# FFN up-projection and conv/SiLU stage: pair-wide tiles, a 512-column product for the gate half, and resized scratch tags

A Trainium2 kernel in Tile, reviewed for correctness before it was run.

## The reference

~~~python
import jax, jax.numpy as jnp
from jax import lax
import numpy as np
D_MODEL = 1024
BATCH = 1
SEQ = 256
DEPTH = 2
HEAD_DIM = 64
SWA_Q_HEADS = 8
SWA_KV_HEADS = 2
SWA_WINDOW = 128
SB_HEADS = 8
SB_Q_BLOCK = 128
MOBA_HEADS = 8
MOBA_BLOCK = 256
MOBA_TOPK = 3
MOBA_Q_CHUNK = 16
BRANCH_WIDTH = 512
N_BRANCHES = 3
D_FF = 2816
CONV_WIDTH = 3
ROPE_THETA = 10000.0
RMS_EPS = 1e-6
IN_SIZES = (
    SWA_Q_HEADS * HEAD_DIM, SWA_KV_HEADS * HEAD_DIM, SWA_KV_HEADS * HEAD_DIM,
    SB_HEADS * HEAD_DIM, SB_HEADS * HEAD_DIM, SB_HEADS * HEAD_DIM,
    MOBA_HEADS * HEAD_DIM, MOBA_HEADS * HEAD_DIM, MOBA_HEADS * HEAD_DIM,
    N_BRANCHES * D_MODEL,
)
D_IN = sum(IN_SIZES)
kernel_name = "hybrid_gated_swa_stickbreak_moba_block"
def rmsnorm(x, g):
    xf = x.astype(jnp.float32)
    y = xf * lax.rsqrt(jnp.mean(xf * xf, axis=-1, keepdims=True) + RMS_EPS)
    return (y * g.astype(jnp.float32)).astype(x.dtype)
def rope_tables(seq):
    inv = ROPE_THETA ** (-jnp.arange(0, HEAD_DIM, 2, dtype=jnp.float32) / HEAD_DIM)
    ang = jnp.arange(seq, dtype=jnp.float32)[:, None] * inv[None, :]
    return jnp.cos(ang), jnp.sin(ang)
def apply_rope(x, cos, sin):
    x1, x2 = jnp.split(x.astype(jnp.float32), 2, axis=-1)
    c = cos[None, :, None, :]
    s = sin[None, :, None, :]
    return jnp.concatenate([x1 * c - x2 * s, x2 * c + x1 * s], axis=-1).astype(x.dtype)
def swa_sink_attention(q, k, v, sinks):
    B, S = q.shape[0], q.shape[1]
    W = SWA_WINDOW
    nblk = S // W
    G = SWA_Q_HEADS // SWA_KV_HEADS
    scale = HEAD_DIM ** -0.5
    qb = q.reshape(B, nblk, W, SWA_KV_HEADS, G, HEAD_DIM)
    kb = k.reshape(B, nblk, W, SWA_KV_HEADS, HEAD_DIM)
    vb = v.reshape(B, nblk, W, SWA_KV_HEADS, HEAD_DIM)
    pad = ((0, 0), (1, 0), (0, 0), (0, 0), (0, 0))
    kk = jnp.concatenate([jnp.pad(kb, pad)[:, :-1], kb], axis=2)
    vv = jnp.concatenate([jnp.pad(vb, pad)[:, :-1], vb], axis=2)
    scores = jnp.einsum('bnqhgd,bnkhd->bnhgqk', qb, kk).astype(jnp.float32) * scale
    qpos = jnp.arange(W)[:, None] + W
    kpos = jnp.arange(2 * W)[None, :]
    diff = qpos - kpos
    band = (diff >= 0) & (diff < W)
    blk = jnp.arange(nblk)[:, None, None]
    valid = band[None] & ((blk * W + kpos[None] - W) >= 0)
    scores = jnp.where(valid[None, :, None, None], scores, -jnp.inf)
    sink = sinks.astype(jnp.float32).reshape(SWA_KV_HEADS, G)[None, None, :, :, None, None]
    sink = jnp.broadcast_to(sink, scores.shape[:-1] + (1,))
    probs = jax.nn.softmax(jnp.concatenate([scores, sink], axis=-1), axis=-1)[..., :-1]
    out = jnp.einsum('bnhgqk,bnkhd->bnqhgd', probs.astype(v.dtype), vv)
    return out.reshape(B, S, SWA_Q_HEADS * HEAD_DIM)
def stick_breaking_attention(q, k, v):
    B, S, H, dh = q.shape
    nblk = S // SB_Q_BLOCK
    scale = dh ** -0.5
    q_blocks = q.reshape(B, nblk, SB_Q_BLOCK, H, dh).transpose(1, 0, 2, 3, 4)
    kpos = jnp.arange(S)
    def block(args):
        q_blk, i = args
        z = jnp.einsum('bqhd,bkhd->bhqk', q_blk, k).astype(jnp.float32) * scale
        qpos = i * SB_Q_BLOCK + jnp.arange(SB_Q_BLOCK)
        past = kpos[None, :] < qpos[:, None]
        log_beta = jax.nn.log_sigmoid(z)
        log_one_minus = jnp.where(past, jax.nn.log_sigmoid(-z), 0.0)
        remain = lax.cumsum(log_one_minus, axis=3, reverse=True) - log_one_minus
        w = jnp.where(past, jnp.exp(log_beta + remain), 0.0)
        return jnp.einsum('bhqk,bkhd->bqhd', w.astype(v.dtype), v)
    out = lax.map(block, (q_blocks, jnp.arange(nblk)))
    return out.transpose(1, 0, 2, 3, 4).reshape(B, S, H * dh)
def moba_attention(q, k, v):
    B, S, H, dh = q.shape
    nb = -(-S // MOBA_BLOCK)
    pad = nb * MOBA_BLOCK - S
    ksel = min(MOBA_TOPK, nb)
    scale = dh ** -0.5
    kp = jnp.pad(k, ((0, 0), (0, pad), (0, 0), (0, 0)))
    vp = jnp.pad(v, ((0, 0), (0, pad), (0, 0), (0, 0)))
    kb = kp.reshape(B, nb, MOBA_BLOCK, H, dh)
    vb = vp.reshape(B, nb, MOBA_BLOCK, H, dh)
    k_mean = jnp.mean(kb.astype(jnp.float32), axis=2)
    gate = jnp.einsum('bshd,bnhd->bhsn', q.astype(jnp.float32), k_mean)
    q_blk = jnp.arange(S) // MOBA_BLOCK
    past_blk = jnp.arange(nb)[None, :] < q_blk[:, None]
    gate = jnp.where(past_blk[None, None], gate, -jnp.inf)
    _, sel = lax.top_k(gate, ksel)
    sel_valid = sel < q_blk[None, None, :, None]
    C = MOBA_Q_CHUNK
    nchunk = S // C
    q_c = q.reshape(B, nchunk, C, H, dh).transpose(1, 0, 2, 3, 4)
    sel_c = sel.reshape(B, H, nchunk, C, ksel).transpose(2, 0, 1, 3, 4)
    valid_c = sel_valid.reshape(B, H, nchunk, C, ksel).transpose(2, 0, 1, 3, 4)
    kb_h = kb.transpose(0, 3, 1, 2, 4)
    vb_h = vb.transpose(0, 3, 1, 2, 4)
    gather = jax.vmap(jax.vmap(lambda blocks, idx: blocks[idx]))
    def chunk(args):
        q_blk, sel_blk, valid_blk, i = args
        t0 = i * C
        qpos = t0 + jnp.arange(C)
        own_start = (t0 // MOBA_BLOCK) * MOBA_BLOCK
        k_own = lax.dynamic_slice_in_dim(kp, own_start, MOBA_BLOCK, axis=1)
        v_own = lax.dynamic_slice_in_dim(vp, own_start, MOBA_BLOCK, axis=1)
        k_sel = gather(kb_h, sel_blk)
        v_sel = gather(vb_h, sel_blk)
        s_sel = jnp.einsum('bqhd,bhqnkd->bhqnk', q_blk, k_sel).astype(jnp.float32) * scale
        s_sel = jnp.where(valid_blk[..., None], s_sel, -jnp.inf).reshape(B, H, C, ksel * MOBA_BLOCK)
        s_own = jnp.einsum('bqhd,bkhd->bhqk', q_blk, k_own).astype(jnp.float32) * scale
        kpos_own = own_start + jnp.arange(MOBA_BLOCK)
        s_own = jnp.where(kpos_own[None, :] <= qpos[:, None], s_own, -jnp.inf)
        p = jax.nn.softmax(jnp.concatenate([s_sel, s_own], axis=-1), axis=-1)
        p_sel = p[..., :ksel * MOBA_BLOCK].reshape(B, H, C, ksel, MOBA_BLOCK).astype(v.dtype)
        p_own = p[..., ksel * MOBA_BLOCK:].astype(v.dtype)
        return (jnp.einsum('bhqnk,bhqnkd->bqhd', p_sel, v_sel)
                + jnp.einsum('bhqk,bkhd->bqhd', p_own, v_own))
    out = lax.map(chunk, (q_c, sel_c, valid_c, jnp.arange(nchunk)))
    return out.transpose(1, 0, 2, 3, 4).reshape(B, S, H * dh)
def causal_depthwise_conv(u, w, b):
    S = u.shape[1]
    up = jnp.pad(u, ((0, 0), (CONV_WIDTH - 1, 0), (0, 0)))
    out = b
    for tap in range(CONV_WIDTH):
        out = out + w[tap] * up[:, tap:tap + S]
    return out
def hybrid_layer(x, cos, sin, norm_mix, w_in, b_gate, sinks, w_branch, w_out,
                 norm_ffn, w_up, conv_w, conv_b, w_down):
    B, S, _ = x.shape
    h = rmsnorm(x, norm_mix)
    proj = h @ w_in
    points = np.cumsum(IN_SIZES)[:-1].tolist()
    qa, ka, va, qb, kb, vb, qc, kc, vc, gates = jnp.split(proj, points, axis=-1)
    heads = lambda t, n: t.reshape(B, S, n, HEAD_DIM)
    o_a = swa_sink_attention(apply_rope(heads(qa, SWA_Q_HEADS), cos, sin),
                             apply_rope(heads(ka, SWA_KV_HEADS), cos, sin),
                             heads(va, SWA_KV_HEADS), sinks)
    o_b = stick_breaking_attention(heads(qb, SB_HEADS), heads(kb, SB_HEADS), heads(vb, SB_HEADS))
    o_c = moba_attention(apply_rope(heads(qc, MOBA_HEADS), cos, sin),
                         apply_rope(heads(kc, MOBA_HEADS), cos, sin),
                         heads(vc, MOBA_HEADS))
    g = jax.nn.sigmoid(gates.reshape(B, S, N_BRANCHES, D_MODEL) + b_gate.reshape(N_BRANCHES, D_MODEL))
    merged = (g[:, :, 0] * (o_a @ w_branch[0])
              + g[:, :, 1] * (o_b @ w_branch[1])
              + g[:, :, 2] * (o_c @ w_branch[2]))
    x = x + merged @ w_out
    h = rmsnorm(x, norm_ffn)
    u = causal_depthwise_conv(h @ w_up, conv_w, conv_b)
    u_a, u_v = jnp.split(u, 2, axis=-1)
    return x + (jax.nn.silu(u_a) * u_v) @ w_down
def setup_inputs(seed: int = 0) -> dict:
    key = jax.random.key(seed)
    ks = jax.random.split(key, 13)
    f32 = jnp.float32
    nrm = lambda k, shape, s: jax.random.normal(k, shape, f32) * s
    return {
        "x": nrm(ks[0], (BATCH, SEQ, D_MODEL), 1.0),
        "norm_mix": 1.0 + nrm(ks[1], (DEPTH, D_MODEL), 0.02),
        "w_in": nrm(ks[2], (DEPTH, D_MODEL, D_IN), D_MODEL ** -0.5),
        "b_gate": nrm(ks[3], (DEPTH, N_BRANCHES * D_MODEL), 0.1),
        "sinks": nrm(ks[4], (DEPTH, SWA_Q_HEADS), 0.5),
        "w_branch": nrm(ks[5], (DEPTH, N_BRANCHES, BRANCH_WIDTH, D_MODEL), BRANCH_WIDTH ** -0.5),
        "w_out": nrm(ks[6], (DEPTH, D_MODEL, D_MODEL), D_MODEL ** -0.5),
        "norm_ffn": 1.0 + nrm(ks[7], (DEPTH, D_MODEL), 0.02),
        "w_up": nrm(ks[8], (DEPTH, D_MODEL, 2 * D_FF), D_MODEL ** -0.5),
        "conv_w": nrm(ks[9], (DEPTH, CONV_WIDTH, 2 * D_FF), CONV_WIDTH ** -0.5),
        "conv_b": nrm(ks[10], (DEPTH, 2 * D_FF), 0.01),
        "w_down": nrm(ks[11], (DEPTH, D_FF, D_MODEL), D_FF ** -0.5),
        "norm_final": 1.0 + nrm(ks[12], (D_MODEL,), 0.02),
    }
def reference(x, norm_mix, w_in, b_gate, sinks, w_branch, w_out, norm_ffn,
              w_up, conv_w, conv_b, w_down, norm_final):
    cos, sin = rope_tables(x.shape[1])
    for layer in range(DEPTH):
        x = hybrid_layer(x, cos, sin, norm_mix[layer], w_in[layer], b_gate[layer],
                         sinks[layer], w_branch[layer], w_out[layer], norm_ffn[layer],
                         w_up[layer], conv_w[layer], conv_b[layer], w_down[layer])
    return rmsnorm(x, norm_final)
_drawn_inputs = setup_inputs
def setup_inputs(seed=0):
    import zlib
    import numpy as np
    out = dict(_drawn_inputs(seed))
    spreads = {}
    factors = {'norm_mix': 3.702, 'sinks': 6.339, 'norm_ffn': 2.819, 'conv_b': 5.614, 'norm_final': 2.893}
    for name, (base, spread) in spreads.items():
        noise = np.random.default_rng([zlib.crc32(name.encode()), seed]).standard_normal(out[name].shape)
        drawn = base * np.exp(spread * noise) if base else spread * noise
        out[name] = __import__('jax').numpy.asarray(drawn.astype(out[name].dtype))
    for name, factor in factors.items():
        out[name] = (out[name] * factor).astype(out[name].dtype)
    return out
~~~

## The kernel before

This version passed the check below.

~~~python
from contextlib import ExitStack, nullcontext
import numpy as np
import concourse.bass as bass
import concourse.tile as tile
from concourse import mybir
from concourse._compat import with_exitstack
F32 = mybir.dt.float32
F32R = mybir.dt.float32r
BF = mybir.dt.bfloat16
AF = mybir.ActivationFunctionType
OP = mybir.AluOpType
AX = mybir.AxisListType
DEPTH = 2
D = 1024
S = 256
KT = 8
FF = 2816
NF = FF // 128
EPS = 1e-6
NEG = -1e30
CB = {"cq": 2304, "ck": 2816, "cv": 3328, "bq": 768, "bk": 1280, "bv": 1792, "aq": 0, "akv": 512}
BRANCHES = (1, 2, 0)
N_PIECE = 2 * 5 + 4 + 1 + 12 + 6 + 4 + 22 + 11
NORM = (5.0, 3.8, 1.4, 2.4)
ROT = (8.0, 4.0)
STICK = (4.0, 8.0, 2.0, 3.0, 10.0)
SOFT = (5.0, 3.0, 1.6, 1.5)
WARM = 10
def _halves(n):
    return np.concatenate([np.arange(0, n, 2), np.arange(1, n, 2)])
def _a(w, c, n=512):
    w, c = w[:, c : c + n][:, _halves(n)], 0
    return [w[512 * i : 512 * i + 512, c : c + n].reshape(4, 128, n).transpose(1, 0, 2).reshape(128, 4 * n) for i in range(2)]
def _b(w, c):
    return w[:, c : c + 256].reshape(8, 128, 2, 128).transpose(1, 2, 0, 3).reshape(128, 2048)
def _pack(w_in, w_branch, w_out, w_up, w_down):
    out = np.empty((DEPTH, N_PIECE, 128, 2048), np.float32)
    order = [0, 4, 1, 5, 2, 6, 3, 7]
    for l in range(DEPTH):
        wi = np.asarray(w_in[l])
        ps = []
        ps += _a(wi, CB["bv"])
        for n in ("bq", "bk"):
            ps += [_b(wi, CB[n]), _b(wi, CB[n] + 256)]
        for n in ("cq", "ck", "cv"):
            ps += _a(wi, CB[n])
        aq = wi[:, :512].reshape(D, 8, 64)[:, order].reshape(D, 512)
        ps += _a(aq, 0)
        p0, p1 = _a(wi, CB["akv"], 256)
        ps.append(np.concatenate([p0, p1], axis=1))
        for h in range(2):
            for i in BRANCHES:
                for c in range(2):
                    ps.append(_b(wi, 3840 + i * D + h * 512 + c * 256))
                wb = np.asarray(w_branch[l, i])[:, h * 512 : h * 512 + 512]
                if i == 0:
                    wb = wb.reshape(8, 64, 512)[order].reshape(512, 512)
                ps.append(wb.reshape(4, 128, 4, 128).transpose(1, 2, 0, 3).reshape(128, 2048))
        for i in range(4):
            ps.append(_b(np.asarray(w_out[l]), 256 * i))
        wu = np.asarray(w_up[l])
        for i in range(11):
            ps += [_b(wu, 256 * i), _b(wu, FF + 256 * i)]
        wd = np.asarray(w_down[l])
        if l < DEPTH - 1:
            wd = wd.reshape(NF, 128, KT, 128).transpose(1, 2, 0, 3).reshape(128, KT * NF * 128)
        else:
            wd = wd.reshape(NF * 128, 2, 512)[:, :, _halves(512)]
            wd = wd.reshape(NF, 128, D).transpose(1, 0, 2).reshape(128, NF * D)
        for i in range(11):
            ps.append(wd[:, 2048 * i : 2048 * i + 2048])
        assert len(ps) == N_PIECE
        for i, p in enumerate(ps):
            out[l, i] = p
    return out
def _constants():
    inv = np.float32(10000.0) ** (-np.arange(0, 64, 2, dtype=np.float32) / np.float32(64))
    ang = np.arange(S, dtype=np.float32)[:, None] * inv[None, :].astype(np.float32)
    c, s = np.cos(ang).astype(np.float32), np.sin(ang).astype(np.float32)
    cc, ss = np.concatenate([c, c], 1), np.concatenate([-s, s], 1)
    rope = np.stack([cc * np.float32(0.125), ss * np.float32(0.125), cc, ss], 1)
    rope = rope.reshape(2, 128, 4, 64).transpose(1, 0, 2, 3).reshape(128, 512).astype(np.float32)
    i = np.arange(128)
    causal = np.where(i[None, :] <= i[:, None], 0.0, NEG)
    window = np.where(i[None, :] > i[:, None], 0.0, NEG)
    strict_t = np.where(i[:, None] < i[None, :], 0.0, NEG)
    zero = np.zeros((128, 128))
    masks = np.concatenate([strict_t, zero, causal, window, causal], 1).astype(np.float32)
    fc = np.concatenate([np.eye(128), -(i[:, None] >= i[None, :]).astype(np.float32), -np.ones((128, 128))], 1).astype(np.float32)
    return rope, masks, fc
@with_exitstack
def trunk(ctx: ExitStack, tc: tile.TileContext, x, wpack, vecs, sinks, gain_out, rope, masks, fc, out):
    nc = tc.nc
    cp = ctx.enter_context(tc.tile_pool(name="cp", bufs=1))
    rawp = ctx.enter_context(tc.tile_pool(name="rawp", bufs=4))
    wp = ctx.enter_context(tc.tile_pool(name="wp", bufs=6))
    xp = ctx.enter_context(tc.tile_pool(name="xp", bufs=1))
    np_ = ctx.enter_context(tc.tile_pool(name="np", bufs=1))
    bp = ctx.enter_context(tc.tile_pool(name="bp", bufs=14))
    tp = ctx.enter_context(tc.tile_pool(name="tp", bufs=2))
    sp_ = ctx.enter_context(tc.tile_pool(name="sp", bufs=2))
    pm = ctx.enter_context(tc.tile_pool(name="pm", bufs=4, space=bass.MemoryType.PSUM))
    pa = ctx.enter_context(tc.tile_pool(name="pa", bufs=4, space=bass.MemoryType.PSUM))
    f3 = lambda a, n=S: a.rearrange("p (k n) -> p k n", n=n)
    def mm(n=512):
        t = pm.tile([128, 512], F32, name="mm", tag="mm")
        return t
    def at():
        return pa.tile([128, 512], F32, name="at", tag="at")
    def blk(dt=F32):
        return bp.tile([128, 1024], dt, name="blk", tag="blk")
    def blk2():
        return blk(F32R).rearrange("p (k h j i) -> p k h j i", k=2, h=2, j=2)
    def parts(mov, k):
        return mov[k // 2][:, k % 2] if isinstance(mov, list) else mov[:, k]
    def turns(v):
        return (v if len(v.shape) == 3 else v.rearrange("p (h i) -> p h i", h=2)).rearrange("p h i -> p i h")
    def unturn(v):
        return v.rearrange("p (i h) -> p h i", h=2) if len(v.shape) == 2 else v.rearrange("p a (i h) -> p a h i", h=2)
    def halves(v):
        return v.rearrange("p (h i) -> p h i", h=2) if len(v.shape) == 2 else v.rearrange("p a (h i) -> p a h i", h=2)
    def half(n=512):
        t = tp.tile([128, 512], F32, name="half", tag="half", bufs=5)
        return t[:, :n]
    def quarter():
        return tp.tile([128, S], F32, name="quarter", tag="quarter", bufs=8)
    clock, tasks, held = [0.0], [], [0]
    def matmul(out, lhsT, rhs, **kw):
        n = 1
        for k in rhs.shape[1:]:
            n *= k
        clock[0] += n / 2400 * (4 if lhsT.dtype == F32 else 1)
        return nc.tensor.matmul(out, lhsT, rhs, **kw)
    def transpose(out, in_):
        clock[0] += 0.11
        nc.tensor.transpose(out, in_, ident)
    def spawn(gen):
        tasks.append([0.0, gen])
        return tasks[-1]
    def resume(task):
        try:
            task[0] = next(task[1]) + clock[0]
        except StopIteration as e:
            tasks.remove(task)
            task[1] = None
    def tick():
        for task in list(tasks):
            if clock[0] >= task[0]:
                resume(task)
                break
    def finish(*ts):
        for task in ts:
            while task[1] is not None:
                resume(task)
    nc.scalar.preload_act_table_set("natural_log_exp_and_others")
    NG = 2 * DEPTH * KT
    gx = xp.tile([128, NG + KT * S], F32, name="gx")
    xT = gx[:, NG:].rearrange("p (k n) -> p k n", k=KT)
    first = [rawp.tile([128, 2048], F32, name="raw", tag="raw") for _ in range(2)]
    for q, a, b in ((nc.scalar, 0, 1), (nc.scalar, 1, 2), (nc.gpsimd, 2, 4), (nc.gpsimd, 4, 6), (nc.gpsimd, 6, 8)):
        c = slice(NG + a * S if a else 0, NG + b * S)
        q.dma_start(gx[:, c], x[:, c])
    for i, a, b in ((0, 0, 1), (0, 1, 2), (0, 2, 4), (1, 0, 2), (1, 2, 4)):
        c = slice(a * 512, b * 512)
        nc.sync.dma_start(first[i][:, c], wpack[0, i, :, c])
    still = cp.tile([128, 512], BF, name="still")
    nc.vector.memset(still, 0.0)
    idle = at()
    for i in range(WARM):
        nc.tensor.matmul(idle, still[:, :128], still, start=True, stop=True)
    fct = cp.tile([128, 384], F32, name="fct")
    nc.sync.dma_start(fct, fc)
    ident = fct[:, 0:128]
    vec = cp.tile([128, DEPTH * 200], F32, name="vec")
    mkt = cp.tile([128, 5, 128], F32, name="mkt")
    rot = cp.tile([128, 2, 4, 64], F32, name="rot")
    sk = cp.tile([128, DEPTH * 8], F32, name="sk")
    def late_constants():
        nc.sync.dma_start(mkt, masks.rearrange("p (m n) -> p m n", m=5))
        nc.sync.dma_start(rot, rope.rearrange("p (t k d) -> p t k d", t=2, k=4))
        nc.sync.dma_start(vec, vecs)
        nc.sync.dma_start(sk, bass.AP(tensor=sinks.tensor, offset=sinks.offset, ap=[[0, 128], [1, DEPTH * 8]]))
    mhalf = cp.tile([128, 1], F32, name="mhalf")
    nc.vector.memset(mhalf, -0.5)
    ones = cp.tile([128, 1], F32, name="ones")
    nc.vector.memset(ones, 1.0)
    nU = cp.tile([128, 256], F32R, name="nU")
    power = sp_.tile([128, 2], F32, name="rn", tag="rn")
    nc.gpsimd.memset(power, 1.0)
    nc.gpsimd.tensor_tensor(power, power, mhalf.to_broadcast([128, 2]), OP.pow)
    def col(l, j):
        return vec[:, l * 200 + j : l * 200 + j + 1]
    def gain(i, k):
        return gx[:, i * KT + k : i * KT + k + 1]
    def new_cut():
        return [wp.tile([128, 1024], F32R, name=n, tag=n) for n in ("whi", "wlo")]
    def weights(l, i, n=1024):
        r = rawp.tile([128, 2048], F32, name="raw", tag="raw")
        nc.sync.dma_start(r, wpack[l, i])
        w = [new_cut() for _ in range(2)]
        for a in range(0, 2048, n):
            hi, lo = (q[:, a % 1024 : a % 1024 + n] for q in w[a // 1024])
            split(hi, lo, r[:, a : a + n])
        return lambda a, n: [q[:, a % 1024 : a % 1024 + n] for q in w[a // 1024]]
    def split(hi, lo, src):
        a = nc.scalar.activation(hi, src, AF.Copy)
        return a, nc.vector.tensor_tensor(lo, src, hi.bitcast(F32), OP.subtract)
    def grow(st, gi, k, ps, squares=True):
        xk = xT[:, k, :]
        if ps is not None:
            for c in range(0, ps.shape[-1], S):
                nc.vector.tensor_tensor(halves(xk), unturn(ps[:, c : c + S]), halves(xk), OP.add)
        if k == 0:
            st["h"] = np_.tile([128, KT, 2, 2, 128], F32R, name="xg", tag="xg")
        hi, lo = (st["h"][:, k, :, j, :] for j in range(2))
        xk = (halves, unturn)[gi % 2](xk)
        a = nc.scalar.activation(hi, xk, AF.Copy, scale=gain(gi, k))
        b = nc.vector.scalar_tensor_tensor(lo, xk, gain(gi, k), hi.bitcast(F32), op0=OP.mult, op1=OP.subtract)
        if squares:
            square(st, k)
        return a, b
    def square(st, k):
        if k == 0:
            st["sum"] = np_.tile([128, S], F32, name="ssum", tag="ssum")
            nc.scalar.activation(st["sum"], xT[:, k, :], AF.Square)
        else:
            sq = quarter()
            nc.scalar.activation(sq, xT[:, k, :], AF.Square)
            nc.vector.tensor_tensor(st["sum"], st["sum"], sq, OP.add)
    def scales(st):
        p = at()
        for t in range(2):
            nc.tensor.matmul(p[:, t : t + 1], st["sum"][:, t * 128 : t * 128 + 128], ones, start=True, stop=True,
                             skip_group_check=True)
        v = sp_.tile([128, 2], F32, name="var", tag="var")
        nc.vector.tensor_scalar(v, p[:, 0:2], 1.0 / D, EPS, op0=OP.mult, op1=OP.add)
        rn = sp_.tile([128, 2], F32, name="rn", tag="rn")
        nc.gpsimd.tensor_tensor(rn, v, mhalf.to_broadcast([128, 2]), OP.pow)
        return rn
    def spread(rn):
        p = at()
        for t in range(2):
            nc.tensor.matmul(p[:, t * 128 : t * 128 + 128], rn[:, t : t + 1].to_broadcast([128, 128]), ident, start=True,
                             stop=True, skip_group_check=True)
        rb = np_.tile([128, S], F32, name="rb", tag="rb")
        nc.vector.tensor_copy(rb, p[:, :S])
        return rb
    def norm_scales(st, wait, gap=NORM[2]):
        yield wait
        st["col"] = scales(st)
        yield gap
        st["row"] = spread(st["col"])
    def scaled(gi, rb):
        h = np_.tile([128, KT, 2, 2, 128], F32R, name="hs", tag="hs")
        order = (halves, unturn)[gi % 2]
        rp = order(rb)
        for c in range(4):
            n = half().rearrange("p (k h i) -> p k h i", k=2, h=2)
            d = slice(2 * c, 2 * c + 2)
            if c == 3:
                nc.gpsimd.tensor_tensor(n, order(xT[:, d, :]), rp.unsqueeze(1).to_broadcast([128, 2, 2, 128]), OP.mult)
                for k in range(2 * c, 2 * c + 2):
                    hi, lo = (h[:, k, :, j, :] for j in range(2))
                    nc.scalar.activation(hi, n[:, k % 2], AF.Copy, scale=gain(gi, k))
                    nc.vector.scalar_tensor_tensor(lo, n[:, k % 2], gain(gi, k), hi.bitcast(F32), op0=OP.mult, op1=OP.subtract)
                continue
            for k in range(2):
                nc.vector.scalar_tensor_tensor(n[:, k], order(xT[:, 2 * c + k, :]), gain(gi, 2 * c + k), rp, op0=OP.mult, op1=OP.mult)
            split(h[:, d, :, 0, :], h[:, d, :, 1, :], n)
        return h
    def three(ps, lh, ll, rh, rl, first, last):
        ps, rh, rl = ps.rearrange("p (i h) -> p i h", h=2), turns(rh), turns(rl)
        matmul(ps, lh, rh, start=first, stop=False)
        matmul(ps, lh, rl, start=False, stop=False)
        matmul(ps, ll, rh, start=False, stop=last)
        tick()
    def two(ps, lh, ll, v, first, last):
        both = v.rearrange("p h j i -> p (j i) h")
        matmul(f3(ps, 2), lh, both, start=first, stop=False)
        matmul(f3(ps[:, :S], 2), ll, turns(v[:, :, 0, :]), start=False, stop=last)
        tick()
    def product(ps, lh, ll, v, first, last):
        if ps.shape[-1] == 2 * S:
            two(ps, lh, ll, v, first, last)
        else:
            three(ps, lh, ll, v[:, :, 0, :], v[:, :, 1, :], first, last)
    def gemm_a(l, i, act, n=512):
        ws = [weights(l, i)] + ([weights(l, i + 1)] if n == 512 else [])
        per = 2048 // n
        ps = [mm(), mm()]
        for t, k in [(t, k) for k in range(8) for t in range(2)]:
            wh, wl = ws[k // per](k % per * n, n)
            three(ps[t][:, :n], act[:, k, t, 0, :], act[:, k, t, 1, :], wh, wl, k == 0, k == 7)
        return ps
    def gemm_b(w, f, mov, ps, nk=8, ks=None):
        for k in ks or range(nk):
            product(ps, *w((f * nk + k) * 128, 128), parts(mov, k), k == 0, k == nk - 1)
    def rotary(dst, ps, t, nh, kind):
        v = ps.rearrange("p (h d) -> p h d", d=64)
        a, b = dst, half(nh * 64)
        av, bv = (q.rearrange("p (h d) -> p h d", d=64) for q in (a, b))
        co = rot[:, t, kind : kind + 1, :].to_broadcast([128, nh, 64])
        nc.vector.tensor_tensor(av, v, co, OP.mult)
        for s in range(2):
            si = rot[:, t, kind + 1 : kind + 2, s * 32 : s * 32 + 32].to_broadcast([128, nh, 32])
            nc.vector.tensor_tensor(bv[:, :, s * 32 : s * 32 + 32], v[:, :, 32 - s * 32 : 64 - s * 32], si, OP.mult)
        nc.vector.tensor_tensor(dst, a, b, OP.add)
    def rotated(dst, ps, nh, kind):
        n = nh // 2
        gs = [half(nh * 64) for _ in range(2)]
        for t, g in enumerate(gs):
            rotary(g, ps[t][:, : nh * 64], t, nh, kind)
        yield ROT[0]
        for t, g in enumerate(gs):
            while held[0] > 3:
                yield 1.0
            p = at()
            for j in range(n):
                transpose(p[:, j * 128 : j * 128 + 128], g[:, j * 128 : j * 128 + 128])
            full, hi, lo = dst
            p = f3(p[:, : n * 128], 128)
            if t == 0:
                nc.vector.tensor_copy(full, p)
            if kind or t:
                c = slice(t * 128, t * 128 + 128) if kind else slice(0, 128)
                split(hi[:, :, c], lo[:, :, c], p)
            yield ROT[1]
    def head_rows(r):
        return slice(r * 64, r * 64 + 64)
    def attend(o_, wt, v, vcol):
        os_ = [at() for _ in range(2)]
        for b, o in enumerate(os_):
            for pp in range(2):
                p = 2 * b + pp
                for w, kt, q, st, en in ((0, 0, 0, True, True), (1, 0, 1, True, False), (2, 1, 1, False, True)):
                    for r in range(2):
                        c = slice(r * 512 + p * 128, r * 512 + p * 128 + 128)
                        matmul(o[head_rows(r), pp * 256 + q * 128 : pp * 256 + q * 128 + 128], v[:, kt, vcol(p, r) : vcol(p, r) + 64],
                               wt[w][:, c], start=st, stop=en, skip_group_check=True)
        for b, o in enumerate(os_):
            split(o_[b][:, :, :, 0, :], o_[b][:, :, :, 1, :], halves(f3(o)))
        yield 1.0
    def attend_shared(o_, wt, v):
        os_ = [at() for _ in range(2)]
        for b, o in enumerate(os_):
            for w, kt, q, st, en in ((0, 0, 0, True, True), (1, 0, 1, True, False), (2, 1, 1, False, True)):
                for r in range(2):
                    c = r * 512 + b * 256
                    matmul(f3(o)[head_rows(r), :, q * 128 : q * 128 + 128], v[:, kt, r * 64 : r * 64 + 64],
                           f3(wt[w][:, c : c + 256], 128), start=st, stop=en, skip_group_check=True)
        for b, o in enumerate(os_):
            split(o_[b][:, :, :, 0, :], o_[b][:, :, :, 1, :], halves(f3(o)))
        yield 1.0
    def stick(o_, qT, kT, v):
        wt = [blk() for _ in range(3)]
        z, sp = {}, {}
        def logits(j, kt, q):
            z[j] = [at() for _ in range(2)]
            held[0] += 2
            for p in range(4):
                for r in range(2):
                    matmul(z[j][r][:, p * 128 : p * 128 + 128], kT[head_rows(r), p, kt * 128 : kt * 128 + 128],
                           qT[head_rows(r), p, q * 128 : q * 128 + 128], start=p == 0, stop=False, skip_group_check=True)
            sp[j] = []
            for zz in z[j]:
                if kt == q:
                    zv = zz.rearrange("p (h q) -> p h q", h=4)
                    nc.vector.tensor_tensor(zv, zv, mkt[:, 0:1, :].to_broadcast([128, 4, 128]), OP.add)
                e = half()
                nc.scalar.activation(e, zz, AF.Abs)
                nc.scalar.activation(e, e, AF.Exp, scale=-1.0)
                nc.scalar.activation(e, e, AF.Ln, bias=1.0)
                s = half()
                nc.vector.scalar_tensor_tensor(s, zz, 0.0, e, op0=OP.max, op1=OP.add)
                ab = blk(F32R)
                split(halves(ab[:, :512]), halves(ab[:, 512:]), unturn(s))
                sp[j].append(ab)
        def remains(j, terms):
            for r in range(2):
                for u, k in terms:
                    for m in range(2):
                        matmul(f3(z[j][r], 2), u, turns(sp[k][r][:, m * 512 : m * 512 + 512]), start=False, stop=(u is terms[-1][0] and m == 1),
                               skip_group_check=True)
                nc.scalar.activation(wt[j][:, r * 512 : r * 512 + 512], z[j][r], AF.Exp)
            held[0] -= 2
        low, every = nU[:, 0:128], nU[:, 128:256]
        logits(2, 1, 1)
        yield STICK[0]
        logits(1, 0, 1)
        yield STICK[1]
        remains(2, [(low, 2)])
        yield STICK[2]
        remains(1, [(low, 1), (every, 2)])
        yield STICK[2]
        logits(0, 0, 0)
        yield STICK[4]
        remains(0, [(low, 0)])
        yield STICK[3]
        yield from attend(o_, wt, v, lambda p, r: (2 * p + r) * 64)
    def softmax(o_, qT, kT, kp, v, vcol, masks_q, sink):
        mx = sp_.tile([128, 16], F32, name="mx", tag="mx")
        sm = sp_.tile([128, 16], F32, name="sm", tag="sm")
        nm = sp_.tile([128, 16], F32, name="nm", tag="nm")
        P = {}
        banks = {}
        for units in (((0, 0), (1, 0)), ((1, 2),)):
            for q, b in units:
                n = (4, 2)[q]
                w = 512 // n
                banks[q, b] = [at(), at()]
                for i in range(n):
                    for m, (x, y) in enumerate(((0, 0),) if q == 0 else ((1, 1), (1, 2), (2, 1))):
                        for r in range(2):
                            matmul(banks[q, b][r][:, i * w : i * w + w], qT[x][head_rows(r), b + i, :],
                                   kT[y][head_rows(r), kp(b + i), :], start=i == 0 and m == 0, stop=q == 0 or m == 2,
                                   skip_group_check=True)
            for q, b in units:
                n = (4, 2)[q]
                w = 512 // n
                for r, s in enumerate(banks[q, b]):
                    c = r * 4 + b
                    cc = slice(q * 8 + c, q * 8 + c + n)
                    if b == 0:
                        P[q, r] = blk()
                    e = P[q, r][:, b * 256 : b * 256 + 512]
                    heads = lambda v: v.rearrange("p (n w) -> p n w", n=n)
                    if q == 0:
                        nc.vector.tensor_tensor(heads(e), heads(s), masks_q[q].unsqueeze(1).to_broadcast([128, n, w]), OP.add)
                        nc.vector.tensor_reduce(mx[:, cc], heads(e), axis=AX.X, op=OP.max)
                        if sink is not None:
                            nc.vector.tensor_tensor(mx[:, cc], mx[:, cc], sink[:, c : c + n], OP.max)
                    else:
                        for i in range(n):
                            j = q * 8 + c + i
                            nc.vector.tensor_tensor_reduce(out=e[:, i * w : i * w + w], in0=s[:, i * w : i * w + w], in1=masks_q[q], scale=1.0,
                                                           scalar=NEG if sink is None else sink[:, c + i : c + i + 1], op0=OP.add, op1=OP.max,
                                                           accum_out=mx[:, j : j + 1])
                    nc.vector.tensor_scalar(nm[:, cc], mx[:, cc], -1.0, None, op0=OP.mult)
                    for i in range(n):
                        j = q * 8 + c + i
                        nc.scalar.activation(e[:, i * w : i * w + w], e[:, i * w : i * w + w], AF.Exp, bias=nm[:, j : j + 1],
                                             accum_out=sm[:, j : j + 1])
                    if sink is not None:
                        es = sp_.tile([128, 8], F32, name="es", tag="es")
                        nc.vector.tensor_tensor(es[:, :n], sink[:, c : c + n], nm[:, cc], OP.add)
                        nc.scalar.activation(es[:, :n], es[:, :n], AF.Exp)
                        nc.vector.tensor_tensor(sm[:, cc], sm[:, cc], es[:, :n], OP.add)
                    rc = sp_.tile([128, 4], F32, name="rc", tag="rc")
                    nc.vector.reciprocal(rc[:, :n], sm[:, cc])
                    if q == 0:
                        nc.vector.tensor_tensor(heads(e), heads(e), rc[:, :n].unsqueeze(2).to_broadcast([128, n, w]), OP.mult)
                    else:
                        for i in range(n):
                            nc.vector.tensor_scalar(e[:, i * w : i * w + w], e[:, i * w : i * w + w], rc[:, i : i + 1], None, op0=OP.mult)
            yield SOFT[0]
        yield SOFT[1]
        wt = [blk() for _ in range(3)]
        for blkid in range(3):
            ts = [at() for _ in range(2)]
            for r, t in enumerate(ts):
                for p in range(4):
                    o = p * 128 if blkid == 0 else p * 256 + (blkid - 1) * 128
                    transpose(t[:, p * 128 : p * 128 + 128], P[min(blkid, 1), r][:, o : o + 128])
            for r, t in enumerate(ts):
                w = wt[blkid][:, r * 512 : r * 512 + 512]
                if r:
                    nc.scalar.activation(w, t, AF.Copy)
                else:
                    nc.vector.tensor_copy(w, t)
            yield SOFT[2]
        yield SOFT[3]
        yield from attend(o_, wt, v, vcol) if vcol else attend_shared(o_, wt, v)
    last = DEPTH - 1
    ctx.enter_context(tc.manual_schedule(engines={mybir.EngineType.PE}))
    for l in range(DEPTH):
        pc = 0
        vB = f3(blk(), 512)
        if l == 0:
            st = {}
            ps = [mm(), mm()]
            for k in range(KT):
                with ExitStack() as es:
                    for q in pair if k else ():
                        es.enter_context(tc.issue_after(q.ins))
                    pair = grow(st, 0, k, None, squares=False)
                c = slice((k % 2) * 512, (k % 2) * 512 + 512)
                if k % 2 == 0:
                    wh, wl = new_cut()
                with tc.issue_after(pair[0].ins), tc.issue_after(pair[1].ins):
                    pair = split(wh[:, c], wl[:, c], first[k // 4][:, (k % 4) * 512 : (k % 4) * 512 + 512])
                for t in range(2):
                    three(ps[t], st["h"][:, k, t, 0, :], st["h"][:, k, t, 1, :], wh[:, c], wl[:, c], k == 0, k == 7)
            ahead = weights(l, 2)
            for k in range(KT):
                square(st, k)
            nc.scalar.activation(nU, fct[:, 128:384], AF.Copy)
        else:
            ps = gemm_a(l, pc, st["h"])
        h = st["h"]
        pc += 2
        vps = ps
        qkB, pend = [], []
        for n in range(2):
            d = f3(blk())
            for c in range(2):
                w = ahead if l == 0 and pc == 2 else weights(l, pc)
                pc += 1
                ps = [(at if n == 0 and c == 1 else mm)() for _ in range(2)]
                if n == 0 and c == 0:
                    tn = spawn(norm_scales(st, NORM[0], NORM[2] if l else NORM[3]))
                for f in range(2):
                    gemm_b(w, f, h, ps[f][:, :S])
                pend += [(2 * c + f, ps[f]) for f in range(2)]
                if n == 0 and c == 0:
                    continue
                if n == 0 and c == 1:
                    finish(tn)
                    rn, rb = st["col"], st["row"]
                    for t in range(2):
                        nc.scalar.activation(vB[:, t, :], vps[t], AF.Copy, scale=rn[:, t : t + 1])
                for f, p in pend:
                    nc.vector.scalar_tensor_tensor(halves(d[:, f, :]), unturn(p[:, :S]), 0.125 if n == 0 else 1.0, halves(rb),
                                                   op0=OP.mult, op1=OP.mult)
                pend = []
            qkB.append(d)
        if l == 0:
            late_constants()
        h = scaled(2 * l, rb)
        if l:
            with tc.issue_after(last_silu.ins):
                nc.scalar.preload_act_table_set("natural_log_exp_and_others")
        new_o = lambda: [blk2() for _ in range(2)]
        oA, oB, oC = (new_o() for _ in range(3))
        ready, done = set(), set()
        def attention():
            yield from stick(oB, qkB[0], qkB[1], vB)
            done.add("B")
            while "C" not in ready or tr[1][1]:
                yield 1.0
            yield from softmax(oC, qkC[0], qkC[1], lambda p: p, vC, lambda p, r: (2 * p + r) * 64, (mkt[:, 2, :], mkt[:, 1:3, :]), None)
            done.add("C")
            while "A" not in ready or tq[1] or tk[1]:
                yield 1.0
            yield from softmax(oA, qA, kA, lambda p: 0, vA, None, (mkt[:, 4, :], mkt[:, 3:5, :]),
                               sk[:, l * 8 : l * 8 + 8])
            done.add("A")
        def until(x):
            while x not in done:
                resume(attn)
        attn = spawn(attention())
        xr = np_.tile([128, 4096], F32R, name="xr", tag="xg")
        x0, x1 = xr[:, :2048], xr[:, 2048:]
        fC = blk()
        qkC = [(f3(fC[:, 0:512], 128), f3(x0[:, 0:512], 128), f3(x0[:, 512:1024], 128)),
               (f3(fC[:, 512:1024], 128), f3(x1[:, 0:1024]), f3(x1[:, 1024:2048]))]
        tr = []
        for n in range(2):
            ps = gemm_a(l, pc, h)
            pc += 2
            tr.append(spawn(rotated(qkC[n], ps, 8, 2 * n)))
        ps = gemm_a(l, pc, h)
        pc += 2
        vC = f3(blk(), 512)
        for t in range(2):
            nc.scalar.activation(vC[:, t, :], ps[t], AF.Copy)
        ready.add("C")
        ps = gemm_a(l, pc, h)
        pc += 2
        fA, rA = blk(), blk(F32R)
        qA = (f3(fA[:, 0:512], 128), f3(rA[:, 0:512], 128), f3(rA[:, 512:1024], 128))
        tq = spawn(rotated(qA, ps, 8, 0))
        ps = gemm_a(l, pc, h, n=256)
        pc += 1
        rk = blk(F32R)
        kA = (f3(fA[:, 512:640], 128), f3(rk[:, 0:256]), f3(rk[:, 256:512]))
        vA = f3(fA[:, 640:896], 128)
        tk = spawn(rotated(kA, ps, 2, 2))
        for t in range(2):
            nc.scalar.activation(vA[:, t, :], ps[t][:, 128:256], AF.Copy)
        ready.add("A")
        mg = []
        for hf in range(2):
            m, mp = blk(), [blk2() for _ in range(2)]
            for i in BRANCHES:
                sg = blk()
                for c in range(2):
                    w = weights(l, pc)
                    pc += 1
                    for f in range(2):
                        p = mm()
                        gemm_b(w, f, h, p if hf else p[:, :S])
                        j = 2 * c + f
                        b = col(l, 176 + i * 8 + hf * 4 + j)
                        g = sg[:, j * S : j * S + S]
                        nc.scalar.activation(g, p[:, :S], AF.Identity, bias=b)
                        if hf:
                            nc.vector.tensor_tensor(g, p[:, S:], g, OP.add)
                nc.scalar.activation(sg, sg, AF.Sigmoid)
                w = weights(l, pc)
                pc += 1
                until("ABC"[i])
                for f in range(4):
                    p = mm()
                    gemm_b(w, f, (oA, oB, oC)[i], p[:, :S], nk=4)
                    c = slice(f * S, f * S + S)
                    if i == BRANCHES[0]:
                        nc.vector.tensor_tensor(m[:, c], p[:, :S], sg[:, c], OP.mult)
                    else:
                        u = quarter()
                        nc.vector.tensor_tensor(u, p[:, :S], sg[:, c], OP.mult)
                        nc.vector.tensor_tensor(m[:, c], m[:, c], u, OP.add)
                    if i == BRANCHES[-1] and f % 2:
                        c = slice((f - 1) * S, f * S + S)
                        split(mp[f // 2][:, :, :, 0, :], mp[f // 2][:, :, :, 1, :], unturn(f3(m[:, c])))
            mg += mp
        st = {}
        for fs in ((0, 1, 2, 3), (4, 5), (6, 7)):
            w = [weights(l, pc + i) for i in range(len(fs) // 2)]
            pc += len(w)
            ps = [mm() if f < 6 else mm()[:, :S] for f in fs]
            for r in range(2):
                for f, p in zip(fs, ps):
                    for k in range(4 * r, 4 * r + 4):
                        product(p, *w[(f - fs[0]) // 2]((f % 2 * 8 + k) * 128, 128), parts(mg, k), k == 0, k == 7)
            for f, p in zip(fs, ps):
                grow(st, 2 * l + 1, f, p)
        h = st["h"]
        tn = spawn(norm_scales(st, NORM[1]))
        gT = []
        def conv(ps, a, i, raw):
            for f in range(2):
                j, p = a * NF + 2 * i + f, ps[f]
                if raw:
                    q = quarter()
                    nc.vector.tensor_tensor(q, p[:, :S], rb, OP.mult)
                    p = q
                u = quarter()
                nc.scalar.activation(u, p[:, :S], AF.Identity, scale=col(l, 88 + j), bias=col(l, 132 + j))
                nc.vector.scalar_tensor_tensor(u[:, 1:S], p[:, 0 : S - 1], col(l, 44 + j), u[:, 1:S], op0=OP.mult, op1=OP.add)
                nc.vector.scalar_tensor_tensor(u[:, 2:S], p[:, 0 : S - 2], col(l, j), u[:, 2:S], op0=OP.mult, op1=OP.add)
                us.append(u)
        ahead = None
        for i in range(11):
            us, pend = [], []
            for a in range(2):
                if (i, a) == (1, 1):
                    h = hs
                w = ahead or weights(l, pc, n=1024 if i else 512)
                ahead = None
                pc += 1
                ps = [(at if a == 0 or i == 10 else mm)() for _ in range(2)]
                if i == 0 and a == 0:
                    gemm_b(w, 0, h, ps[0][:, :S], ks=range(7))
                    gemm_b(w, 1, h, ps[1][:, :S], ks=range(7))
                    for f in range(2):
                        gemm_b(w, f, h, ps[f][:, :S], ks=[7])
                    finish(tn)
                    rb = st["row"]
                    hs = scaled(2 * l + 1, rb)
                else:
                    for f in range(2):
                        gemm_b(w, f, h, ps[f][:, :S])
                if i == 0:
                    pend.append((ps, a))
                    if a == 0:
                        continue
                else:
                    pend = [(ps, a)]
                if i == 0 and a:
                    ahead = weights(l, pc)
                for ps, a in pend:
                    conv(ps, a, i, h is not hs)
            for f in range(2):
                k = 2 * i + f
                if k % 2 == 0:
                    gT.append(blk2())
                sa = quarter()
                last_silu = nc.scalar.activation(sa, us[f], AF.Silu)
                g = quarter()
                nc.vector.tensor_tensor(g, sa, us[2 + f], OP.mult)
                split(*(parts(gT, k)[:, :, j, :] for j in range(2)), halves(g))
            if l == last and i == 3:
                xe = np_.tile([128, 4096], F32, name="xe", tag="xg")
                xn, gB = f3(xe[:, : 2 * D], D), xe[:, 2 * D : 3 * D]
                nc.sync.dma_start(gB, bass.AP(tensor=gain_out.tensor, offset=gain_out.offset, ap=[[0, 128], [1, D]]))
            if l == last and 4 <= i < 8:
                t, c = divmod(i - 4, 2)
                p = mm()
                for j in range(4):
                    transpose(p[:, j * 128 : j * 128 + 128], xT[:, 4 * c + j, t * 128 : t * 128 + 128])
                nc.scalar.activation(xn[:, t, c * 512 : c * 512 + 512], p, AF.Copy)
        if l < last:
            st = {}
            for f in range(KT):
                p = mm() if f < KT - 1 else mm()[:, :S]
                for k in range(NF):
                    j = f * NF + k
                    if j % 16 == 0:
                        w = weights(l, pc)
                        pc += 1
                    product(p, *w((j % 16) * 128, 128), parts(gT, k), k == 0, k == NF - 1)
                grow(st, 2 * l + 2, f, p)
        assert pc == N_PIECE - (11 if l == last else 0)
    ps = [[mm(), mm()] for _ in range(2)]
    ws = [weights(last, pc + i) for i in range(NF // 2)]
    tail = NF - 4
    order = [(t, c, k) for k in range(tail) for t in range(2) for c in range(2)]
    order += [(t, c, k) for t in range(2) for c in range(2) for k in range(tail, NF)]
    for t, c, k in order:
        wh, wl = ws[k // 2]((k % 2) * 1024 + c * 512, 512)
        three(ps[t][c], parts(gT, k)[:, t, 0, :], parts(gT, k)[:, t, 1, :], wh, wl, k == 0, k == NF - 1)
        if k < NF - 1:
            continue
        if c == 0:
            y = blk()
            ss = sp_.tile([128, 2], F32, name="ss", tag="ss")
            v = sp_.tile([128, 1], F32, name="v", tag="v")
        cs = slice(c * 512, c * 512 + 512)
        nc.vector.tensor_tensor(xn[:, t, cs], ps[t][c], xn[:, t, cs], OP.add)
        nc.scalar.activation(half(), xn[:, t, cs], AF.Square, accum_out=ss[:, c : c + 1])
        nc.vector.tensor_tensor(y[:, cs], xn[:, t, cs], gB[:, cs], OP.mult)
        if c == 0:
            nc.vector.tensor_scalar(v, ss[:, 0:1], 1.0 / D, EPS, op0=OP.mult, op1=OP.add)
            continue
        nc.vector.scalar_tensor_tensor(v, ss[:, 1:2], 1.0 / D, v, op0=OP.mult, op1=OP.add)
        r = sp_.tile([128, 1], F32, name="r", tag="r")
        nc.gpsimd.tensor_tensor(r, v, mhalf, OP.pow)
        for c in range(2):
            cs = slice(c * 512, c * 512 + 512)
            if c == 0:
                nc.scalar.activation(y[:, cs], y[:, cs], AF.Copy, scale=r[:, 0:1])
            else:
                nc.vector.tensor_scalar(y[:, cs], y[:, cs], r[:, 0:1], None, op0=OP.mult)
            (nc.scalar if c == 0 else nc.sync).dma_start(out[0, t * 128 : t * 128 + 128, cs], y[:, cs])
def kernel(x, norm_mix, w_in, b_gate, sinks, w_branch, w_out, norm_ffn, w_up, conv_w, conv_b, w_down, norm_final):
    import concourse.bacc as bacc
    from concourse.bass_utils import run_bass_kernel_spmd
    rope, masks, fc = _constants()
    vecs = np.concatenate(
        [np.asarray(conv_w).reshape(DEPTH, 132, 128), np.asarray(conv_b).reshape(DEPTH, 44, 128), np.asarray(b_gate).reshape(DEPTH, 24, 128)], 1)
    nm, nf = np.asarray(norm_mix), np.asarray(norm_ffn)
    gains = np.stack([nm[0], nf[0], nm[1], nf[1]]).reshape(2 * DEPTH * KT, 128).T
    xt = np.asarray(x).reshape(S, KT, 128).transpose(2, 1, 0).reshape(128, KT * S)
    vecs = np.ascontiguousarray(vecs.transpose(2, 0, 1).reshape(128, DEPTH * 200))
    arrays = {
        "x": np.ascontiguousarray(np.concatenate([gains, xt], 1)),
        "wpack": _pack(w_in, w_branch, w_out, w_up, w_down),
        "vecs": vecs,
        "sinks": np.ascontiguousarray(np.asarray(sinks).reshape(-1)),
        "gain_out": np.ascontiguousarray(norm_final),
        "rope": rope,
        "masks": masks,
        "fc": fc,
    }
    nc = bacc.Bacc("TRN2", target_bir_lowering=False, num_devices=1)
    ins = {}
    for name, a in arrays.items():
        ins[name] = nc.dram_tensor(f"in_{name}", a.shape, mybir.dt.from_np(a.dtype), kind="ExternalInput").ap()
    out = nc.dram_tensor("out", (1, S, D), F32, kind="ExternalOutput").ap()
    with tile.TileContext(nc) as tc:
        trunk(tc, *ins.values(), out)
    r = run_bass_kernel_spmd(nc, [{f"in_{k}": a for k, a in arrays.items()}], core_ids=[0])
    return r.results[0]["out"]
~~~

## The change

The change makes the feed-forward inner loop work on both 128-feature blocks of a pair at once: the conv results sit side by side in one 512-wide `half()` tile, so SiLU, the gating product and the hi/lo split each run once per pair. For the gate half (`a == 0`) from `i == 2` on, the GEMM uses the two-matmul form that streams hi and lo of the activation through one weight load. `conv` then folds the upper 256 PSUM columns into the lower ones. The scratch tags change from 5 `half` and 8 `quarter` slots to 7 and 4 to match the new use.

~~~diff
--- before.py
+++ after.py
@@ -119,12 +119,12 @@
         return v.rearrange("p (i h) -> p h i", h=2) if len(v.shape) == 2 else v.rearrange("p a (i h) -> p a h i", h=2)
     def halves(v):
         return v.rearrange("p (h i) -> p h i", h=2) if len(v.shape) == 2 else v.rearrange("p a (h i) -> p a h i", h=2)
     def half(n=512):
-        t = tp.tile([128, 512], F32, name="half", tag="half", bufs=5)
+        t = tp.tile([128, 512], F32, name="half", tag="half", bufs=7)
         return t[:, :n]
     def quarter():
-        return tp.tile([128, S], F32, name="quarter", tag="quarter", bufs=8)
+        return tp.tile([128, S], F32, name="quarter", tag="quarter", bufs=4)
     clock, tasks, held = [0.0], [], [0]
     def matmul(out, lhsT, rhs, **kw):
         n = 1
         for k in rhs.shape[1:]:
@@ -626,20 +626,25 @@
                 grow(st, 2 * l + 1, f, p)
         h = st["h"]
         tn = spawn(norm_scales(st, NORM[1]))
         gT = []
-        def conv(ps, a, i, raw):
+        def conv(ps, a, i, raw, both):
+            us.append(half())
             for f in range(2):
                 j, p = a * NF + 2 * i + f, ps[f]
                 if raw:
                     q = quarter()
                     nc.vector.tensor_tensor(q, p[:, :S], rb, OP.mult)
                     p = q
-                u = quarter()
+                elif both:
+                    q = quarter()
+                    nc.scalar.activation(q, p[:, S:], AF.Copy)
+                    nc.vector.tensor_tensor(q, p[:, :S], q, OP.add)
+                    p = q
+                u = us[-1][:, f * S : f * S + S]
                 nc.scalar.activation(u, p[:, :S], AF.Identity, scale=col(l, 88 + j), bias=col(l, 132 + j))
                 nc.vector.scalar_tensor_tensor(u[:, 1:S], p[:, 0 : S - 1], col(l, 44 + j), u[:, 1:S], op0=OP.mult, op1=OP.add)
                 nc.vector.scalar_tensor_tensor(u[:, 2:S], p[:, 0 : S - 2], col(l, j), u[:, 2:S], op0=OP.mult, op1=OP.add)
-                us.append(u)
         ahead = None
         for i in range(11):
             us, pend = [], []
             for a in range(2):
@@ -658,9 +663,9 @@
                     rb = st["row"]
                     hs = scaled(2 * l + 1, rb)
                 else:
                     for f in range(2):
-                        gemm_b(w, f, h, ps[f][:, :S])
+                        gemm_b(w, f, h, ps[f] if a == 0 and i > 1 else ps[f][:, :S])
                 if i == 0:
                     pend.append((ps, a))
                     if a == 0:
                         continue
@@ -668,18 +673,14 @@
                     pend = [(ps, a)]
                 if i == 0 and a:
                     ahead = weights(l, pc)
                 for ps, a in pend:
-                    conv(ps, a, i, h is not hs)
-            for f in range(2):
-                k = 2 * i + f
-                if k % 2 == 0:
-                    gT.append(blk2())
-                sa = quarter()
-                last_silu = nc.scalar.activation(sa, us[f], AF.Silu)
-                g = quarter()
-                nc.vector.tensor_tensor(g, sa, us[2 + f], OP.mult)
-                split(*(parts(gT, k)[:, :, j, :] for j in range(2)), halves(g))
+                    conv(ps, a, i, h is not hs, a == 0 and i > 1)
+            gT.append(blk2())
+            g = half()
+            last_silu = nc.scalar.activation(g, us[0], AF.Silu)
+            nc.vector.tensor_tensor(g, g, us[1], OP.mult)
+            split(*(gT[i][:, :, :, j, :] for j in range(2)), halves(f3(g)))
             if l == last and i == 3:
                 xe = np_.tile([128, 4096], F32, name="xe", tag="xg")
                 xn, gB = f3(xe[:, : 2 * D], D), xe[:, 2 * D : 3 * D]
                 nc.sync.dma_start(gB, bass.AP(tensor=gain_out.tensor, offset=gain_out.offset, ap=[[0, 128], [1, D]]))
~~~

## The check

The check is the build for the chip, then a run in the instruction-level simulator with its race detector on. The run must end, and the outputs must be finite and agree with the reference within bounds. The ways it can end:

A. it passes
B. a data race: two accesses to the same memory (SBUF, PSUM or DRAM) that nothing orders, a PSUM bank conflict among them
C. a semaphore race: a wait that different increments can meet, or an increment or clear that is not ordered with a wait and can change what the wait sees
D. deadlock or hang: instructions wait on each other for ever, whether the build finds the cycle, the simulator stops, or the run times out
E. NaN or inf turns up in an output or on the way
F. wrong values: finite, but they differ from the reference by more than the check allows
G. a read of memory that was never written or still holds another tile's data, or an access out of bounds
H. the build refuses the kernel: no space, an operand or instruction that the hardware rules do not allow, or a check of the builder such as low-precision accumulation
I. the chip stops the program with an error

## The review, before the run

**Slots and deadlock (highest risk).**
- Space is unchanged: 5·2 KiB + 8·1 KiB = 18 KiB per partition before, and 7·2 + 4·1 = 18 KiB after.
- `quarter` falls from 8 to 4, but the long-lived users have moved away. The four `u` tiles, `sa` and `g` are now `half` tiles or slices of them.
- The remaining quarters are short-lived. `sq` is read by one add into `st["sum"]`. The merge `u` is read by one add into `m`. The conv `q` is read by one Identity and two shifted multiply-adds, and in the fold first by its own in-place add. No reader of a quarter needs a later quarter.
- A conv `q` needs a `half` slot for its reader. Halves go in the order us0, us1, g, three per trip. us0 is freed by the SiLU and us1 by the product. `g` is freed by the split into `gT[i]`. At most three are needed to finish a trip, and there are seven.
- In trip 0 the four halves of `scaled` come first. They depend only on `rb`, `xT` and the `hs` slot, whose old readers are earlier PE work. The earlier phases (rotary, stick) ran with five, and seven only loosens them.
- `blk` still gets one `gT` tile per trip: 11, plus two `y`, is 13 of 14.

**PSUM.**
- `ps[f] if a == 0 and i > 1` passes a full [128, 512] `at()` tile, so `product` takes `two`. At k = 0 the first matmul starts all 512 columns, so `p[:, S:]` is fully written. The `ll` matmul then accumulates into the first 256.
- It is the same form as `gemm_b(w, f, h, p if hf else p[:, :S])` in the gate code, with an `h` of the same layout.
- The tile is one bank either way, so the count of four `at` banks is unchanged. In trip 0 that is two for `ps`, one in `scales` and one in `spread`.
- The fold reads the bank on ScalarE (`activation(q, p[:, S:], AF.Copy)`), then on VectorE (`tensor_tensor(q, p[:, :S], q, OP.add)`). The second needs `q`, so the two reads are ordered. VectorE has only one PSUM input.

**Flag alignment.**
- `conv` gets `a == 0 and i > 1`, the same condition as the GEMM.
- Trip 0 and (1,0) use the raw `h`, so `h is not hs` is true and `both` is false. (1,1) and every later `a == 1` product write `ps[f][:, :S]` and read only that. `both` never meets `raw`, so the `elif` loses no case.

**Layout.**
- `two` writes column j·256 + 2i + h. `three` writes 2i + h. Both halves of the wide product therefore use the same token order, and adding them column by column is right.
- With `gi` odd, `unturn` makes 2i + h the natural token order. The shifts by one and two are thus time shifts.
- They are taken inside `u = us[-1][:, f * S : f * S + S]`, so block 0 does not leak into block 1.
- `us[0]` is the gate half and `us[1]` the value half, also in trip 0 where `pend` holds both.
- `halves(f3(g))` and `gT[i][:, :, :, j, :]` are both [128, 2, 2, 128]. `parts(gT, k)` reads `mov[k // 2][:, k % 2]`, which is block f of trip i. `attend` already splits with this shape.

**Uninitialised reads.** Identity fills all 256 columns of each `u`, for f = 0 and 1, before SiLU reads 512. SiLU fills `g` before the in-place product, whose operands overlap exactly.

**Host-side names.** `conv` sees the rebound `us` through its closure. `last_silu` is still an activation handle for `issue_after`. The removed `k` is not used afterwards.

**Numerics.** The same three fp32r products are summed, with the hi·lo part added once in fp32 rather than in PSUM. The difference is rounding. The clock cost also matches: 512 + 256 columns against 3·256.

**Least trust:** the `quarter` tag at four slots beside the new `half` order in trips 0 to 2. The dependency order above closes it.

Chances: A 93%, B 1%, C 0.5%, D 2.5%, E 0.3%, F 1.2%, G 0.5%, H 0.8%, I 0.2%.

Forecast: A.

## The result

The version passed the check. It also gave the right result on a Trainium2 chip.

## An earlier try

An earlier version of this change read memory that it had not written, or went out of bounds:

~~~text
RuntimeError: Attempt to read data for psum tensor mm_3116 (id: 132) accessed memory that's potentially conflicting with
  - mm_2621 (line 106, id: 118)
~~~

From that version to this one:

~~~diff
--- before.py
+++ after.py
@@ -627,7 +627,7 @@
         h = st["h"]
         tn = spawn(norm_scales(st, NORM[1]))
         gT = []
-        def conv(ps, a, i, raw):
+        def conv(ps, a, i, raw, both):
             us.append(half())
             for f in range(2):
                 j, p = a * NF + 2 * i + f, ps[f]
@@ -635,7 +635,7 @@
                     q = quarter()
                     nc.vector.tensor_tensor(q, p[:, :S], rb, OP.mult)
                     p = q
-                elif p.shape[-1] == 2 * S:
+                elif both:
                     q = quarter()
                     nc.scalar.activation(q, p[:, S:], AF.Copy)
                     nc.vector.tensor_tensor(q, p[:, :S], q, OP.add)
@@ -674,7 +674,7 @@
                 if i == 0 and a:
                     ahead = weights(l, pc)
                 for ps, a in pend:
-                    conv(ps, a, i, h is not hs)
+                    conv(ps, a, i, h is not hs, a == 0 and i > 1)
             gT.append(blk2())
             g = half()
             last_silu = nc.scalar.activation(g, us[0], AF.Silu)
~~~

## Which parts matter

Each of these was run through the same check:

- the change without its part at lines 123 to 126 (from `t = tp.tile([128, 512], F32, name="half", tag="half", bufs=5)`) of the kernel before: passed the check
- the change without its part at lines 637 to 637 (from `u = quarter()`) of the kernel before: was refused by the build ("  line 756, in kernel: with tile.TileContext(nc) as tc:")

## Why

**The fold and the product must agree on width.** `at()` and `mm()` both return [128, 512] tiles, and `conv` receives them whole. The width that was written is chosen only at the GEMM: `[:, :S]` for the first product of trip 0, and after that by `ps[f] if a == 0 and i > 1 else ps[f][:, :S]`. The call `conv(ps, a, i, h is not hs, a == 0 and i > 1)` repeats that condition.
- Trip 0 and (1, 0) still use the unscaled `h`, so `raw` is true there and `both` is false.
- (1, 1) and every later `a == 1` product write 256 columns and skip both the `raw` branch and the fold.

The earlier try decides how much this matters. It tested `elif p.shape[-1] == 2 * S:`. That is true for every tile not taken by `raw`, because `p` is the whole tile whatever part of it was written. In code order the first such tile is at (1, 1), an `mm()` tile with only columns 0 to 255 written. The fold's `p[:, S:]` then reads bytes that belong to an earlier occupant of the slot. The simulator reported a read of `mm_3116` against `mm_2621`, both of tag `mm`. Among the tiles that `conv` receives, below `i == 10` that tag is used only for `a == 1`, which fits. Which trip `mm_3116` belongs to, and which phase wrote `mm_2621`, the message does not say. The step to the passing version is the flag alone.

**The wide product.** In `two`, the first matmul covers 512 columns with `start=first`, and the low-weight matmul adds to `ps[:, :S]`. The hi·lo term stays in columns 256 to 511, in the same 2i + h order, so adding column by column gives, up to rounding, the sum that `three` forms in PSUM. Using `p[:, :S]` alone would drop hi·lo; this was not run.

**Two engines on one bank.** ScalarE reads `p[:, S:]` into `q`. VectorE then reads `p[:, :S]` together with `q`, so the dependence on `q` separates the two reads. VectorE also has one PSUM input, not two. The PSUM page of the Trainium skill says a second PSUM tensor input reads as zeros with no error, so adding the two halves directly would have been wrong on a chip (not run).

**The pair tile.** `us.append(half())` comes first. Each block then writes `us[-1][:, f * S : f * S + S]` with a full-width Identity, and only afterwards the shifted updates inside that slice. SiLU reads all 512 columns. The run that kept `u = quarter()` left the two `us` tiles with a reader and no writer. The build refused it as the `TileContext` closed. The printed line gives the place and not the reason; a tile that is never first-written, and so never gets a slot, is the likely cause.

**Slot counts.** Space is 18 KiB either way: 5·2 + 8·1 and 7·2 + 4·1. The run without the resize passed, and so did the full change. The new counts are therefore not needed to pass the check: five `half` slots pass beside eight quarters, and four quarters pass beside seven halves. Five halves with four quarters was not run.

**The in-place product.** `nc.vector.tensor_tensor(g, g, us[1], OP.mult)` uses the same pattern for input and output, so each element is read before it is replaced.

The runs do not isolate the numerics of the fold, or the gain in speed.

## On a chip

The version gave the right result on a Trainium2 chip, so the simulator pass left nothing open in that run. The earlier try would probably not be stopped there: by the Trainium skill's PSUM page, bytes that a matmul does not write keep their old data and stay readable by VectorE and ScalarE, so stale columns would be added without an error (not run).

## The review in hindsight

The forecast was right. The step that decided it is "Flag alignment", which compares the argument of `conv` with the condition at the GEMM and goes through trip 0, (1,0), (1,1) and the later `a == 1` products. The earlier try shows that this was the dangerous spot: the same code with a shape test in place of the flag failed the check.

One ranking looks wrong afterwards. "Least trust" went to "the `quarter` tag at four slots beside the new `half` order in trips 0 to 2". The run without the resize passed too, so both sets of counts pass the check; how much room either leaves was not measured. The fragile place was the one closed in two bullets: the shape of the tile cannot tell `conv` a half-written tile from a full one, since both are [128, 512]. The "Uninitialised reads" paragraph covered only SBUF tiles; that `p[:, S:]` is written wherever it is read was argued under "PSUM" and "Flag alignment".

## What to carry to other kernels

When a consumer reads a wider part of a tile than before, check which columns were written on every path, not the shape of the tile: here the earlier try tested the shape, and full and half-written PSUM tiles have the same one. Where a producer and a consumer choose their width in different places, compare the two conditions trip by trip, or pass one flag to both. When several small tiles are merged into one, see that every writer now targets the merged tile; the run that left the writers on the old tile, so that the merged tile had none, was refused by the build.
